# A change to a kernel

A Trainium2 kernel in raw Bass. Each change is traced through the code before it is run; then its result is given, and at the end why.

## The inputs

From the reference program:

~~~python
D_MODEL = 1024
BATCH = 1
SEQ = 1024
DEPTH = 1
DEC_BATCH = 8
DEC_SEQ = 1
PAST_LEN = 8192
PAGE_SIZE = 128
EPS = 1e-6
POOL_GROUPS = 4
POOL_IN = D_MODEL // 2
POOL_GC = POOL_IN // POOL_GROUPS
POOL_OUT_GC = D_MODEL // POOL_GROUPS
POOL_WINDOWS = (2, 4, 8, 16)
POOL_HIST = max(POOL_WINDOWS) - 1
RET_HEADS = 4
RET_DK = D_MODEL // 8
RET_DV = D_MODEL // RET_HEADS
RET_CHUNK = 128
ROPE_BASE = 10000.0
N_GROUPS = 4
EXPERTS_PER_GROUP = 8
N_EXPERTS = N_GROUPS * EXPERTS_PER_GROUP
TOP_K_EXPERT = 2
D_EXPERT = D_MODEL // 4
MOE_BLOCK = 128
QK_W = RET_HEADS * RET_DK
V_W = RET_HEADS * RET_DV
IN_SPLITS = (POOL_IN, POOL_IN + QK_W, POOL_IN + 2 * QK_W, POOL_IN + 2 * QK_W + V_W, POOL_IN + 2 * QK_W + V_W + D_MODEL)
IN_WIDTH = POOL_IN + 2 * QK_W + V_W + 2 * D_MODEL
kernel_name = 'hybrid_pool_retention_hmoe_step'
_drawn_inputs = setup_inputs
def setup_inputs(seed: int = 0) -> dict:
    key = jax.random.key(seed)
    ks = jax.random.split(key, 18)
    def nrm(k, shape, scale):
        return jax.random.normal(k, shape, jnp.float32) * scale
    return {
        'x_prompt': nrm(ks[0], (BATCH, SEQ, D_MODEL), 1.0),
        'x_sample': nrm(ks[1], (DEC_BATCH, DEC_SEQ, D_MODEL), 1.0),
        'state_pool': nrm(ks[2], (DEPTH, DEC_BATCH, POOL_HIST, POOL_IN), 1.0),
        'state_ret': nrm(ks[3], (DEPTH, DEC_BATCH, RET_HEADS, RET_DK, RET_DV), 0.5),
        'g_mix': 1.0 + nrm(ks[4], (DEPTH, D_MODEL), 0.05),
        'w_in': nrm(ks[5], (DEPTH, D_MODEL, IN_WIDTH), D_MODEL ** -0.5),
        'w_pool': nrm(ks[6], (DEPTH, POOL_GROUPS, POOL_GC, POOL_OUT_GC), POOL_GC ** -0.5),
        'pool_scale': 1.0 + nrm(ks[7], (DEPTH, D_MODEL), 0.1),
        'ret_gn': 1.0 + nrm(ks[8], (DEPTH, D_MODEL), 0.05),
        'w_out': nrm(ks[9], (DEPTH, D_MODEL, D_MODEL), D_MODEL ** -0.5),
        'g_ffn': 1.0 + nrm(ks[10], (DEPTH, D_MODEL), 0.05),
        'w_grp': nrm(ks[11], (DEPTH, D_MODEL, N_GROUPS), D_MODEL ** -0.5),
        'w_exp': nrm(ks[12], (DEPTH, D_MODEL, N_GROUPS, EXPERTS_PER_GROUP), D_MODEL ** -0.5),
        'w1': nrm(ks[13], (DEPTH, N_EXPERTS, D_MODEL, D_EXPERT), D_MODEL ** -0.5),
        'w3': nrm(ks[14], (DEPTH, N_EXPERTS, D_MODEL, D_EXPERT), D_MODEL ** -0.5),
        'w2': nrm(ks[15], (DEPTH, N_EXPERTS, D_EXPERT, D_MODEL), D_EXPERT ** -0.5),
        'g_final': 1.0 + nrm(ks[16], (D_MODEL,), 0.05),
    }
def setup_inputs(seed=0):
    import zlib
    import numpy as np
    out = dict(_drawn_inputs(seed))
    spreads = {}
    factors = {}
    for name, (base, spread) in spreads.items():
        noise = np.random.default_rng([zlib.crc32(name.encode()), seed]).standard_normal(out[name].shape)
        drawn = base * np.exp(spread * noise) if base else spread * noise
        out[name] = __import__('jax').numpy.asarray(drawn.astype(out[name].dtype))
    for name, factor in factors.items():
        out[name] = (out[name] * factor).astype(out[name].dtype)
    return out
~~~

## The kernel

This version passes the check below. Parts that the changes do not touch are left out, as marked.

~~~python
from contextlib import ExitStack
import numpy as np
import concourse.bass as bass
from concourse import mybir
F32 = mybir.dt.float32
F32R = mybir.dt.float32r
BF16 = mybir.dt.bfloat16
I32 = mybir.dt.int32
ALU = mybir.AluOpType
ACT = mybir.ActivationFunctionType
AX = mybir.AxisListType.X
P = 128
D = 1024
KT = D // P
SEQ, NB, NTOK = 1024, 8, 1032
NT = 9
CH = SEQ // P
TC = NTOK // 3
H = 4
DV = 256
# ... lines 21 to 25 left out
NE, EPG, FE = 32, 8, 256
SPILL = 16
NBLK = NE + SPILL
SLOTS = 3
# ... lines 30 to 32 left out
def shape_constants():
# ... lines 34 to 43 left out
    scale = P ** -0.5
# ... lines 45 to 81 left out
class Region:
    def __init__(self, nc, start, size):
        self.nc, self.at, self.end, self.where = nc, start, start + size, {}
    def place(self, name, shape, dtype):
        t = self.nc.alloc_sbuf_tensor_at(name, list(shape), dtype, offset=self.at)
        self.where[name] = self.at
        self.at += -(-int(np.prod(shape[1:])) * 4 // 32) * 32
        assert self.at <= self.end, (name, self.at - self.end)
        return t
class Steps:
    def __init__(self, eng, sem, carrier=None):
        self.eng, self.sem, self.carrier, self.base, self.n = eng, sem, carrier, 0, 0
    def do(self, ins):
        ins.then_inc(self.sem, 1)
        self.n += 1
        self.eng.wait_ge(self.sem, self.base + self.n)
        if self.carrier is not None:
            self.eng.sem_inc(self.carrier, 1)
# ... lines 100 to 121 left out
def step_kernel(nc, x_prompt, x_sample, state_pool, state_ret, g_mix, w_in, w_pool, pool_scale, ret_gn,
                w_out, g_ffn, w_grp, w_exp, w1, w3, w2, g_final, c_cs, c_hc, c_misc,
                y_prompt, y_sample, pool_p, ret_p, pool_s, ret_s):
    w_in = w_in[0].rearrange("(k p) n -> p k n", p=P)
    w_out = w_out[0].rearrange("(k p) n -> p k n", p=P)
    x_p = x_prompt[0]
# ... lines 128 to 134 stand in the diff
        banks = [ctx.enter_context(nc.psum_tensor(f"bank{i}", [P, 512], F32)) for i in range(8)]
        base = -(-nc.sbuf_base // 32) * 32
        size = (nc.sbuf_top - base) // 32 * 32
        ctx.enter_context(nc.sbuf_tensor("arena", [P, size // 4], F32))
        whole = Region(nc, base, size)
# ... lines 140 to 144 left out
        at_W = whole.at
# ... lines 146 to 183 left out
        x2 = rh.place("x2", [P, NT, D], F32)
# ... lines 185 to 191 left out
        rc = Region(nc, at_small, whole.end - at_small)
        xr = [rc.place(f"x_again{i}", [P, D], F32) for i in range(2)]
        h2 = [rc.place(f"h2_{i}", [P, D], F32) for i in range(2)]
        h2T = [rc.place(f"h2T{i}", [P, KT, P], F32) for i in range(2)]
        junk_c = rc.place("junk_c", [P, D], F32)
        gffn_b = rc.place("gffn_b", [P, D], F32)
        wr = rc.place("w_router", [P, KT, 36], F32)
        pick_s = rc.place("pick_scratch", [P, 48], F32)
        wide = rc.place("wide", [P, NE], F32)
        tmp_pos = rc.place("tmp_pos", [P, 2, NE], F32)
        gffn8 = rc.place("gffn8", [P, P], F32)
        planes = nc.alloc_sbuf_tensor_at("planes", [P, NT, 2, 2, NE], BF16, offset=rc.at)
        rc.at += NT * 2 * 2 * NE * 2
        slot_hot = nc.alloc_sbuf_tensor_at("slot_hot", [P, NT, 2, P], BF16, offset=rc.at)
        rc.at += NT * 2 * P * 2
        rc.at = max(rc.at, at_small + 4 * (3 * D + 2 * D + 4 * D + 4 * FE + 5 * FE))
        vec = rc.place("vec", [P, 8, NT], F32)
        e4 = rc.place("e4", [P, NT, 4], F32)
        pair_w = rc.place("pair_w", [P, NT, 2], F32)
# ... lines 211 to 218 stand in the diff
        rc.at += NT * NE * 2
        before_b = nc.alloc_sbuf_tensor_at("before_b", [P, NT + 1, NE], BF16, offset=rc.at)
        rc.at += (NT + 1) * NE * 2
        count_b = nc.alloc_sbuf_tensor_at("count_b", [P, 2, P], BF16, offset=rc.at)
        rc.at += 2 * P * 2
# ... lines 224 to 231 left out
        rs_ = Region(nc, rm.where[f"w13_{SLOTS - 1}"], 4 * 2 * KT * FE)
        ov_wide = rs_.place("ov_wide", [P, NE, 8], F32)
        ov_w = rs_.place("ov_w", [P, SPILL, NE], F32)
        ov_tmp = rs_.place("ov_tmp", [P, 2 * NT, NE], F32)
        ov_t8 = rs_.place("ov_t8", [P, 2 * NT, 8], F32)
# ... lines 237 to 244 stand in the diff
        w2_hi = rr.place("w2_hi", [P, 4, 512], F32R)
        rx = Region(nc, at_small, whole.end - at_small)
        xg = [rx.place(f"xg{i}", [P, D], F32) for i in range(SLOTS)]
        yb = [rx.place(f"y{i}", [P, D], F32) for i in range(2)]
        xT = [[rx.place(f"xT_{n}{i}", [P, KT, P], F32R) for n in ("hi", "lo")] for i in range(2)]
        aT = [[rx.place(f"aT_{n}{i}", [P, 2, P], F32R) for n in ("hi", "lo")] for i in range(2)]
        sig = [rx.place(f"sig{i}", [P, FE], F32) for i in range(2)]
# ... lines 252 to 259 stand in the diff
        HX, TX = 27, 36
        STAT, MEAN, VAR, GUESS, HALF, TMP, NOW, GCOL, EPSC, GFCOL = 48, 54, 55, 56, 57, 58, 60, 72, 80, 84
# ... lines 262 to 277 left out
        const_in = [sem("const_in_a"), sem("const_in_b")]
        rows_in = [sem(f"rows_in{t}") for t in range(NT)]
        raw_in = [sem(f"raw_in{i}") for i in range(3)]
        misc_in = sem("misc_in")
        gains_in = sem("gains_in")
        wvg_in = [sem(f"wvg_in{j}") for j in range(3)]
        ss_in = [sem(f"sample_state_in{i}") for i in range(2)]
        ss_out = [sem(f"sample_state_out{i}") for i in range(2)]
        st_out, u_out, fixed_out = sem("state_out"), sem("u_out"), sem("fixed_out")
        wo_in = [sem(f"w_out_in{k}") for k in range(3, KT)]
# ... lines 288 to 293 stand in the diff
        xg_in = [sem(f"xg_in{i}") for i in range(SLOTS)]
        part_out = [sem(f"part_out{i}") for i in range(SLOTS)]
        y_out = sem("y_out")
        mix_out = [sem(f"mixed_out{i}") for i in range(2)]
        by_pe = {n: sem(n) for n in (
# ... lines 299 to 302 left out
        by_act = {n: sem(n) for n in (
            "sq_done", "h_hi", "w_hi", "u_ev", "hist_ev", "ut_ev", "kz_ev", "v_ev", "sig_done",
            "m_hi", "sq2_done", "h2a_ev", "exp_done", "up_hi", "down_hi", "xT_hi_ev", "sig2_done", "aT_hi_ev",
            "y_ev", "sq3_done",
            "root_done", "root2_done", "root3_done")}
        by_dve = {n: sem(n) for n in (
# ... lines 309 to 318 stand in the diff
        steps_dve, steps_f, steps_front = sem("steps_dve"), sem("steps_f"), sem("steps_front")
        steps_c, steps_gate, steps_spill = sem("steps_c"), sem("steps_gate"), sem("steps_spill")
        carrier = {n: sem(f"carry_{n}") for n in ("pool", "sp", "dve")}
# ... lines 322 to 324 left out
        def after(n):
            return max(n, 0) + 1 if isinstance(n, int) else n + 1
        def carried(eng, who):
            eng.sem_inc(carrier[who], 1)
# ... lines 329 to 343 left out
        def is_first(t, n):
            return isinstance(t, int) and t < n
# ... lines 346 to 381 left out
        ROUND = 2 * SLOTS
# ... lines 383 to 391 left out
        def uses(s, g):
            return 2 * g + s // SLOTS + 1
        MAIN_USES = [len(range(s, NE, SLOTS)) for s in range(SLOTS)]
# ... lines 395 to 399 left out
        def spilled(eng, step, build=None):
            eng.wait_ge(S["spill_known"], after(1))
            many = eng.value_load(spill[0:1, 2 * SPILL:2 * SPILL + 1], min_val=0, max_val=SPILL)
            with eng.If(many > 0):
                if build is not None:
                    build()
                eng.wait_ge(S["spill_built"], after(1))
                with eng.Fori(0, SPILL) as i:
                    live = eng.value_load(spill[0:1, bass.ds(i, 1)], min_val=0, max_val=1)
                    with eng.If(live > 0):
                        step(NE + i, i)
                    eng.nop()
                eng.nop()
        ORDER = [CH] + list(range(CH))
        def rows_of(n):
# ... lines 415 to 424 stand in the diff
                sp.wait_ge(S["ct_mm"], after(2 * (t - 1)))
            sp.wait_ge(mix_out[s], 16 * ((5 - s) * (H - 1) + 1) + 16 * (t // 2))
            if t == CH:
                sp.dma_start(mi[s][0:NB, :], mixed_d[SEQ:NTOK, :]).then_inc(mi_in[s], 16)
            else:
                sp.dma_start(mi[s][:, :], mixed_d[t * P:(t + 1) * P, :]).then_inc(mi_in[s], 16)
        def load_x(sp, t):
# ... lines 432 to 434 left out
            if t == CH:
                sp.dma_start(xr[s][0:NB, :], x_s).then_inc(xr_in[s], 16)
# ... lines 437 to 450 left out
        def stage_c_sp(sp):
            sp.wait_ge(S["sum_done"], after(9 * H))
            sp.dma_start(gffn_b[:, :], g_ffn[0:1, :].to_broadcast([P, D])).then_inc(route_in, 16)
# ... lines 454 to 478 left out
            sp.dma_start(gfin_b[:, :], g_final.unsqueeze(0).to_broadcast([P, D])).then_inc(gains_in, 16)
# ... lines 480 to 482 left out
            def more(b, i):
                sp.wait_ge(S["down_used"], after(4 * b))
                carried(sp, "sp")
                e = sp.value_load(spill[0:1, bass.ds(i + SPILL, 1)], min_val=0, max_val=NE - 1)
                up_weights(sp, e, 0)
                down_weights(sp, e, 0)
            spilled(sp, more)
# ... lines 490 to 498 stand in the diff
                    sp.wait_ge(S["y_done"], after(n + 1 + half.start // 512))
                    sp.dma_start(dst[:, half], x2[rows_of(n), t, half]).then_inc(y_out, 16)
            sp.wait_ge(y_out, 16 * (NT + 1))
        def stage_c_act(act):
            act.wait_ge(S["v_mm"], after(9 * H))
            round_wout_rest(act, range(3, 4))
            def high(t):
                s = t % 2
                for b in range(2):
                    act.wait_ge(S["ct_mm"], after(2 * t + b + 1))
                    act.wait_ge(S["w_mm"], after(t - 1))
                    act.activation(mT[s][0][:, 4 * b:4 * b + 4, :].rearrange("p k n -> p (k n)"), banks[b][:, :],
                                   ACT.Copy).then_inc(S["m_hi"], 1)
# ... lines 512 to 533 left out
            def up_high(b, s, g, k):
                if k == 0:
                    act.wait_ge(w13_in[s % SLOTS], 32 * uses(s, g))
# ... lines 537 to 539 left out
                act.activation(hi, whole_w, ACT.Copy).then_inc(S["up_hi"], 1)
            def down_high(b, slot, used, j):
                if j == 0:
                    act.wait_ge(w2_in[slot], 16 * used)
                act.wait_ge(S["down_used"], after(4 * (b - 1) + j + 1))
                whole_w, hi, _ = down_piece(slot, j)
                act.activation(hi, whole_w, ACT.Copy).then_inc(S["down_hi"], 1)
            def x_high(b, s2):
                for n in range(2):
# ... lines 549 to 551 left out
                    act.activation(xT[s2][0][:, 4 * n:4 * n + 4, :].rearrange("p k n -> p (k n)"), banks[n][:, :],
                                   ACT.Copy).then_inc(S["xT_hi_ev"], 1)
            def sigmoid(b, s2):
                act.wait_ge(S["up_used"], after(KT * (b + 1)))
                act.wait_ge(S["a_done"], after(b - 1))
                act.activation(sig[s2][:, :], banks[2 + s2][:, 0:FE], ACT.Sigmoid).then_inc(S["sig2_done"], 1)
            def a_high(b, s2):
                act.wait_ge(S["at_mm"], after(b + 1))
                act.wait_ge(S["down_used"], after(4 * (b - 1)))
# ... lines 561 to 570 stand in the diff
            def step_m(b, s, g):
                last = isinstance(b, int) and b == NE - 1
                if not last:
# ... lines 574 to 597 left out
            def more(b, i):
                act.wait_ge(w13_in[0], 32 * (MAIN_USES[0] + i + 1))
                for k in range(KT):
                    act.wait_ge(S["up_used"], after(KT * (b - 1) + k + 1))
                    whole_w, hi, _ = up_piece(0, k)
                    act.activation(hi, whole_w, ACT.Copy).then_inc(S["up_hi"], 1)
# ... lines 604 to 608 left out
                for s in range(1, SLOTS):
                    act.wait_ge(part_out[s], 16 * MAIN_USES[s])
                act.wait_ge(part_out[0], 16 * (MAIN_USES[0] + i))
                y_out_of_psum(b, 0)
            spilled(act, more)
# ... lines 614 to 620 stand in the diff
                for a, b in NORM_GROUPS:
                    if b == n + 1:
                        act.wait_ge(S["sq3_done"], after(b))
# ... lines 624 to 628 left out
        def stage_c_pe(pe, last_samples):
            pe.wait_ge(S["sig_done"], after(9 * H))
            def mixed_over(t):
                s = t % 2
                for b in range(2):
# ... lines 634 to 636 left out
                    for j in range(4):
                        mm = pe.transpose(banks[b][:, j * P:(j + 1) * P], mi[s][:, (4 * b + j) * P:(4 * b + j + 1) * P],
                                          ident)
                    mm.then_inc(S["ct_mm"], 1)
            def out_product(t, ks):
# ... lines 642 to 645 left out
                for k in ks:
                    if t == 0:
                        pe.wait_ge(S["w_lo"], after(WOUT0 + (2 * k + 2 if k < 3 else 4 + k)))
                    for xi, wi in ((0, 0), (0, 1), (1, 0)):
                        for n in range(2):
                            mm = pe.matmul(banks[4 - 2 * s + n][:, :], mT[s][xi][:, k, :],
# ... lines 652 to 657 left out
            def x2_over(t, b):
# ... lines 659 to 664 left out
                for j in range(4):
                    k = 4 * b + j
                    mm = pe.transpose(out[:, j * P:(j + 1) * P], x2[:, t, k * P:(k + 1) * P], ident)
                mm.then_inc(S["t2_mm"], 1)
            def router(t):
# ... lines 670 to 675 left out
                for k in range(KT):
                    mm = pe.matmul(banks[7][:, at:at + 36], h2T[t % 2][:, k, :], wr[:, k, :], start=(k == 0),
                                   stop=(k == KT - 1))
                mm.then_inc(S["l_mm"], 1)
            def count(t):
# ... lines 681 to 683 left out
                mm = pe.matmul(banks[7][:, at:at + NE], count_b[:, 0, :], both_b[:, t, :], start=True, stop=(t == 0))
                if t > 0:
                    pe.wait_ge(S["before_done"], after(t))
                    mm = pe.matmul(banks[7][:, at:at + NE], count_b[:, 1, :], before_b[:, t, :], start=False, stop=True)
                mm.then_inc(S["count_mm"], 1)
            def listing(t):
                pe.wait_ge(S["hot_done"], after(t + 1))
                for j in range(2):
                    for a in range(2):
                        mm = pe.matmul(banks[2][:, 0:NE], slot_hot[:, t, j, :], planes[:, t, a, j, :],
# ... lines 694 to 731 left out
            pe.matmul(banks[7][:, TOTAL:TOTAL + NE], count_b[:, 1, :], before_b[:, NT, :], start=True, stop=True)\
                .then_inc(S["count_mm"], 1)
# ... lines 734 to 740 stand in the diff
                pe.wait_ge(xg_in[slot], 16 * used)
                view = xg[slot][:, :].rearrange("p (d k) -> p k d", k=KT)
                for n in range(2):
                    pe.wait_ge(S["xT_lo_ev"], after(2 * (b - 1) + n + 1))
                    for j in range(4):
                        mm = pe.transpose(banks[n][:, j * P:(j + 1) * P], view[:, 4 * n + j, :], ident)
                    mm.then_inc(S["xt2_mm"], 1)
            def up(b, slot, s2):
                pe.wait_ge(S["a_done"], after(b - 1))
                out = banks[2 + s2][:, :].rearrange("p (j f) -> p j f", j=2)
                for k in range(KT):
                    if k % 4 == 0:
                        pe.wait_ge(S["xT_lo_ev"], after(2 * b + k // 4 + 1))
                    pe.wait_ge(S["up_lo"], after(KT * b + k + 1))
                    _, hi, lo = up_piece(slot, k)
                    mm = three(pe, out, [t[:, k, :] for t in xT[s2]], [hi, lo], k == 0, k == KT - 1)
                    mm.then_inc(S["up_used"], 1)
            def a_over(b, s2):
                pe.wait_ge(S["a_done"], after(b + 1))
                pe.wait_ge(S["aT_lo_ev"], after(b))
                view = aa[s2][:, :].rearrange("p (f i) -> p i f", i=2)
                for i in range(2):
                    mm = pe.transpose(banks[4][:, i * P:(i + 1) * P], view[:, i, :], ident)
                mm.then_inc(S["at_mm"], 1)
            def down(b, slot, s2):
                pe.wait_ge(S["aT_lo_ev"], after(b + 1))
                pe.wait_ge(S["y_ev"], after(2 * b))
                for j in range(4):
                    pe.wait_ge(S["down_lo"], after(4 * b + j + 1))
                    _, hi, lo = down_piece(slot, j)
# ... lines 771 to 778 stand in the diff
                    down(b - 1, (s - 1) % SLOTS, (s - 1) % 2)
                a_over(b, s % 2)
# ... lines 781 to 797 left out
        def stage_c_dve(dve):
# ... lines 799 to 804 left out
            def along(v, n):
                return v.unsqueeze(2).to_broadcast([P, v.shape[1], n])
# ... lines 807 to 811 left out
            def norm(t):
# ... lines 813 to 899 left out
            dve.wait_ge(S["list_mm"], after(1))
            do(dve.tensor_scalar(idx_pair[:, 0:NE], banks[2][:, 0:NE], 4096.0, None, ALU.add))
            do(dve.tensor_scalar(idx_tok[:, 0:NE], idx_pair[:, 0:NE], 1, None, ALU.logical_shift_right))
            dve.sem_inc(S["routed"], 1)
# ... lines 904 to 908 left out
            def pair_weights():
                total, pg, e12 = vec[:, 2, :], vec[:, 7, :], vec[:, 6, :]
                dve.wait_ge(S["exp_done"], after(2))
                dve.tensor_reduce(pg, e4[:, :, :], AX, ALU.add)
                do(dve.tensor_scalar(total, e12, 1.0, None, ALU.add))
                dve.reciprocal(pg, pg)
# ... lines 915 to 920 stand in the diff
                dve.wait_ge(S["up_hi"], after(KT * b + k + 1))
                whole_w, hi, lo = up_piece(slot, k)
                dve.tensor_tensor(lo, whole_w, hi, ALU.subtract).then_inc(S["up_lo"], 1)
            def down_low(b, slot, j):
                dve.wait_ge(S["down_hi"], after(4 * b + j + 1))
                whole_w, hi, lo = down_piece(slot, j)
                dve.tensor_tensor(lo, whole_w, hi, ALU.subtract).then_inc(S["down_lo"], 1)
            def x_low(b, s2):
                for n in range(2):
                    dve.wait_ge(S["xT_hi_ev"], after(2 * b + n + 1))
                    hi, lo = (t[:, 4 * n:4 * n + 4, :].rearrange("p k n -> p (k n)") for t in xT[s2])
                    dve.tensor_tensor(lo, banks[n][:, :], hi, ALU.subtract).then_inc(S["xT_lo_ev"], 1)
            def gate(b, s2):
                steps_g.round_(start, b, 1)
                dve.wait_ge(S["sig2_done"], after(b + 1))
                dve.wait_ge(S["a_done"], after(b))
                steps_g.do(dve.tensor_tensor(act1[:, :], banks[2 + s2][:, 0:FE], sig[s2][:, :], ALU.mult))
                dve.wait_ge(S["at_mm"], after(b - 1))
                dve.tensor_tensor(aa[s2][:, :], banks[2 + s2][:, FE:2 * FE], act1[:, :], ALU.mult)\
                    .then_inc(S["a_done"], 1)
            def a_low(b, s2):
                dve.wait_ge(S["aT_hi_ev"], after(b + 1))
                hi, lo = (t[:, :, :].rearrange("p i n -> p (i n)") for t in aT[s2])
                dve.tensor_tensor(lo, banks[4][:, 0:2 * P], hi, ALU.subtract).then_inc(S["aT_lo_ev"], 1)
            def step_m(b, s, g):
                last = isinstance(b, int) and b == NE - 1
                if not last:
# ... lines 948 to 953 stand in the diff
                    x_low(b + 1, (s + 1) % 2)
# ... lines 955 to 964 stand in the diff
            dve.wait_ge(S["count_mm"], after(NT + 1))
            thr = misc[:, THR:THR + 8]
            st.do(dve.tensor_tensor(ov_wide[:, :, :], along(banks[7][:, TOTAL:TOTAL + NE], 8),
                                    thr.unsqueeze(1).to_broadcast([P, NE, 8]), ALU.is_gt))
            st.do(dve.tensor_reduce(ov_vec[:, 0, 0:1], ov_wide[:, :, :].rearrange("p e k -> p (e k)"), AX, ALU.add))
            dve.tensor_copy(spill[:, 2 * SPILL:2 * SPILL + 1], ov_vec[:, 0, 0:1]).then_inc(S["spill_known"], 1)
            def spill_list():
# ... lines 972 to 985 left out
                st.do(dve.tensor_tensor(blk, blk, q, ALU.add))
                st.do(dve.tensor_scalar(q, q, 1.0, None, ALU.min))
                st.do(dve.tensor_tensor(blk, blk, q, ALU.mult))
                hot = ov_planes[:, :, 0:SPILL]
                st.do(dve.tensor_tensor(hot, iota[:, 1:SPILL + 1].unsqueeze(1).to_broadcast([P, 2 * NT, SPILL]),
# ... lines 991 to 996 stand in the diff
                                        along(iota[:, 0:SPILL], NE), ALU.is_le))
                st.do(dve.tensor_reduce(ov, ov_w[:, :, :], AX, ALU.add) if NE == SPILL else
                      dve.tensor_reduce(ov[:, 0:SPILL], ov_w[:, :, :], AX, ALU.add))
                st.do(dve.tensor_scalar(spill[:, SPILL:2 * SPILL], ov[:, 0:SPILL], NE - 1.0, None, ALU.min))
# ... lines 1001 to 1006 stand in the diff
                st.do(dve.tensor_tensor(idx_pair[:, NE:NBLK], gap, pair, ALU.add))
                st.do(dve.tensor_scalar(idx_tok[:, NE:NBLK], idx_pair[:, NE:NBLK], 1, None, ALU.logical_shift_right))
                dve.sem_inc(S["spill_built"], 1)
            def more(b, i):
                for k in range(KT):
                    up_low(b, 0, k)
                x_low(b, 0)
                gate(b, 0)
                a_low(b, 0)
                for j in range(4):
# ... lines 1017 to 1029 stand in the diff
                    dve.scalar_tensor_tensor(out=x2[r, t, half], in0=x2[r, t, half], scalar=small[r, RS + n:RS + n + 1],
                                             in1=gfin_b[r, half], op0=ALU.mult, op1=ALU.mult)\
# ... lines 1032 to 1040 stand in the diff
                else:
                    scale_rows(n)
        def stage_c_pool(pool):
            for t in range(NT):
                s = t % 2
# ... lines 1046 to 1095 stand in the diff
            for s in range(SLOTS):
                pool.wait_ge(part_out[s], 16 * MAIN_USES[s])
            pool.sem_inc(S["parts_ready"], 1)
        @block.sync
        def _(sp):
            begin(sp, by_sp)
            def load_tile(t):
                sp.dma_start(xall[:, t, :], x_p[t * P:(t + 1) * P, :]).then_inc(rows_in[t], 16)
# ... lines 1104 to 1118 left out
            sp.dma_start(xall[0:P - NB, CH, :], x_p[LAST:SEQ, :]).then_inc(rows_in[CH], 16)
            sp.dma_start(xall[P - NB:P, CH, :], x_s).then_inc(rows_in[CH], 16)
# ... lines 1121 to 1124 left out
            for j in range(3):
                col = (1536, 2560, 3584)[j]
                sp.dma_start(wvg_raw[:, j, :, :], w_in[:, :, col:col + DV]).then_inc(wvg_in[j], 16)
            sp.dma_start(gn_b[:, :], ret_gn[0:1, :].to_broadcast([P, D])).then_inc(gains_in, 16)
# ... lines 1129 to 1214 left out
        def _(act):
# ... lines 1216 to 1223 left out
            def high_group(g, ks):
                at = group_cols(g)
                for k in ks:
                    act.wait_ge(S["xt_mm"], after(KT * g + k + 1))
                    act.activation(hT[0][:, k, at], turned(g, k)[:, 0:at.stop - at.start], ACT.Identity,
                                   scale=small[:, GCOL + k:GCOL + k + 1]).then_inc(S["h_hi"], 1)
# ... lines 1230 to 1261 left out
            def head(h, first, last):
# ... lines 1263 to 1293 left out
                for c in range(NT):
# ... lines 1295 to 1300 left out
                    act.activation(kz[c % 2][lo:P, :], banks[4][lo:P, 0:P], ACT.Copy if c == CH else ACT.Identity,
                                   scale=P ** -0.5 if c == CH else head_col(0)).then_inc(S["kz_ev"], 1)
# ... lines 1303 to 1324 left out
        def _(pe):
# ... lines 1326 to 1328 left out
            def h_over(g):
                for ks in (range(0, 6), range(6, KT)):
                    for t in range(3 * g, 3 * g + 3) if g < 2 else (CH, 6, 7):
# ... lines 1332 to 1334 left out
                        for k in ks:
                            pe.wait_ge(S["h_lo"], after(KT * g + k - 5))
                            mm = pe.transpose(turned(g, k)[:, at:at + P], xall[:, t, k * P:(k + 1) * P], ident)
                            if t % 3 == 2 if g < 2 else t == 7:
                                mm.then_inc(S["xt_mm"], 1)
            def attend_samples(h, n):
                def grow(g):
                    pe.wait_ge(S["s_upd"], after(4 * h + g - 1))
                    for i in range(2):
                        mm = pe.matmul(banks[2 + g % 2][:, i * DV:(i + 1) * DV], kblk[Q3:P, 2 * g + i, :],
                                       vb[0][Q3:P, :], start=True, stop=True)
                    mm.then_inc(S["skv_mm"], 1)
                def read(g):
                    pe.wait_ge(S["s_upd"], after(4 * h + g + 1))
                    for i in range(2):
                        b = 2 * g + i
                        mm = pe.matmul(banks[6][Q3:P, 0:DV], qm[:, b, :], sst[g % 2][:, i, :],
# ... lines 1352 to 1366 left out
            def first_products():
                for i, (j, tc) in enumerate(FIRST):
# ... lines 1369 to 1376 left out
                    for k in range(KT):
# ... lines 1378 to 1381 left out
                        mm = three(pe, out, [w[:, j, k, :] for w in wuqk],
# ... lines 1383 to 1388 left out
            def head(h, first):
                if first:
                    first_products()
                for n in range(9 if not first else 0):
# ... lines 1393 to 1403 left out
                    for k in range(KT):
                        mm = three(pe, out, [w[:, j, k, :] for w in wuqk],
# ... lines 1406 to 1704 left out
                    pool.tensor_tensor(mixed[s][:, :], onorm[:, :], pgate[:, :], ALU.add).then_inc(S["sum_done"], 1)
# ... lines 1706 to 1733 left out
        args.append(nc.dram_tensor(name, a.shape, _mybir.dt.from_np(a.dtype), kind="ExternalInput").ap())
# ... lines 1735 to 1739 left out
~~~

## The check

Each version is built for the chip and then run in the instruction-level simulator with its race detector on. The run must end, and the outputs must be finite and agree with the reference within bounds. A version can fail by a data race, a semaphore race, a deadlock, NaN or inf, wrong values, a read of memory that it has not written, or a refusal by the build. The simulator fills memory that was never written with NaN and refuses most reads of bytes that still belong to an earlier tile. The race detector takes semaphore waits and drains, with what follows from them, as order. Queue order serves between TensorE's matmuls and transposes, except in the row-tile case below; on another engine it does not order a compute instruction's write after an earlier compute instruction's read, whatever the distance. It also counts as data races, when nothing orders them, two engines on one PSUM bank and 32-partition quadrant, reads included; two matmuls from different row tiles of one tiling mode into one bank and quadrant; and two Pool instructions in which different Q7 cores both read or both write the same 16 partitions, the cores being counted from each operand's start partition. A wait on an engine's compute instruction covers its earlier compute instructions. Most reads of SBUF or PSUM bytes last written under another tensor's name are refused, padding included.

## Change 1, to the kernel above

~~~diff
--- before.py
+++ after.py
@@ -128,7 +128,7 @@
     x_s = x_sample.rearrange("b o d -> (b o) d")
     mixed_d = nc.dram_tensor("mixed_d", [NTOK, D], F32).ap()
     h2_d = nc.dram_tensor("h2_d", [NTOK, D], F32).ap()
-    part_d = nc.dram_tensor("part_d", [2 * NTOK, D], F32).ap()
+    sum_d = nc.dram_tensor("sum_d", [NTOK, D], F32).ap()
     with ExitStack() as ctx:
         def sem(name):
             return ctx.enter_context(nc.semaphore(name))
@@ -211,8 +211,12 @@
         idx_tok = rc.place("idx_tok", [P, NBLK], I32)
         idx_pair = rc.place("idx_pair", [P, NBLK], I32)
         spill = rc.place("spill", [P, 2 * SPILL + 1], I32)
-        icol = [rc.place(f"icol{i}", [P, 1], I32) for i in range(SLOTS)]
-        jcol = [rc.place(f"jcol{i}", [P, 1], I32) for i in range(SLOTS)]
+        icol = [rc.place(f"icol{i}", [P, 1], I32) for i in range(2 * SLOTS)]
+        slot_w = rc.place("slot_w", [P, NBLK], F32)
+        w_split = rc.place("w_split", [P, 2 * NT, 3], F32)
+        w_rest = rc.place("w_rest", [P, 2 * NT], F32)
+        w_bf = nc.alloc_sbuf_tensor_at("w_bf", [P, 2 * NT], BF16, offset=rc.at)
+        rc.at += -(-2 * NT * 2 // 32) * 32
         chosen = rc.place("chosen", [P, 2 * NT, NE], F32)
         pos = rc.place("pos", [P, 2 * NT], F32)
         both_b = nc.alloc_sbuf_tensor_at("both_b", [P, NT, NE], BF16, offset=rc.at)
@@ -237,8 +241,8 @@
         ov_vec = rs_.place("ov_vec", [P, 8, NBLK], F32)
         ov_hot = nc.alloc_sbuf_tensor_at("ov_hot", [P, 2 * NT, P], BF16, offset=rs_.at)
         rs_.at += 2 * NT * P * 2
-        ov_planes = nc.alloc_sbuf_tensor_at("ov_planes", [P, 2 * NT, 3 * SPILL], BF16, offset=rs_.at)
-        rs_.at += 2 * NT * 3 * SPILL * 2
+        ov_planes = nc.alloc_sbuf_tensor_at("ov_planes", [P, 2 * NT, 6 * SPILL], BF16, offset=rs_.at)
+        rs_.at += 2 * NT * 6 * SPILL * 2
         assert rs_.at <= rs_.end
         rr = Region(nc, at_rest, at_hT + 2 * KT * NTOK * 4 - at_rest)
         w13_hi = rr.place("w13_hi", [P, KT, 2, FE], F32R)
@@ -252,8 +256,7 @@
         act1 = rx.place("act1", [P, FE], F32)
         aa = [rx.place(f"a{i}", [P, FE], F32) for i in range(2)]
         assert rx.at <= rc.where["vec"], (rx.at, rc.where["vec"])
-        rf = Region(nc, at_W, 2 * 3 * KT * (P + DV) * 4)
-        parts = [rf.place(f"parts{i}", [P, 2, D], F32) for i in range(NT)]
+        w_planes = nc.alloc_sbuf_tensor_at("w_planes", [P, 2 * NT, 3, NE], BF16, offset=rx.where["y1"])
         gfin_b = rc.place("gfin_b", [P, D], F32)
         junk_f = rc.place("junk_f", [P, D], F32)
         SS, MS, RS = 0, 9, 18
@@ -288,6 +291,7 @@
         mi_in = [sem(f"mixed_in{i}") for i in range(2)]
         xr_in = [sem(f"x_again_in{i}") for i in range(2)]
         h2_out = [sem(f"h2_out{i}") for i in range(2)]
+        x2_out = sem("x2_out")
         route_in = sem("router_weights_in")
         w13_in = [sem(f"w13_in{i}") for i in range(SLOTS)]
         w2_in = [sem(f"w2_in{i}") for i in range(SLOTS)]
@@ -309,10 +313,10 @@
             "zeroed", "normed", "g_col", "now_ready", "h_lo", "w_lo", "qk_ev", "wp_ready", "pool_ready", "scm_done", "qx_done",
             "state_new", "rstd_done", "o_used", "on_ready", "pg_ready", "kblk_done", "qm_done", "s_upd",
             "m_lo", "x2_done", "h2_done", "h2b_ev", "wr_done", "exp_ready", "chosen_done", "before_done",
-            "hot_done", "routed", "spill_known", "spill_hot", "spill_built", "up_lo", "down_lo", "xT_lo_ev", "a_done", "aT_lo_ev", "x3_done",
+            "hot_done", "routed", "spill_known", "spill_hot", "spill_built", "up_lo", "down_lo", "xT_lo_ev", "a_done", "aT_lo_ev", "slot_w",
             "y_done")}
         by_pool = {n: sem(n) for n in (
-            "sgn_done", "sum_done", "icol_done", "jcol_done",
+            "sgn_done", "sum_done", "icol_done",
             "parts_ready")}
         by_sp = {n: sem(n) for n in ("head_stored",)}
         S = {**by_pe, **by_act, **by_dve, **by_pool, **by_sp}
@@ -415,10 +419,9 @@
             return slice(0, NB if ORDER[n] == CH else P)
         def halves_of(n):
             return (slice(0, D),) if n < NT - 1 else (slice(0, 512), slice(512, D))
-        NORM_GROUPS = ((0, 6), (6, 8), (8, 9))
-        TAIL = [("add", n) for n in range(7)] + [("norm", 0)] + [("scale", n) for n in range(3)] \
-            + [("add", 7), ("add", 8), ("norm", 1)] + [("scale", n) for n in (3, 4)] + [("norm", 2)] \
-            + [("scale", n) for n in range(5, 9)]
+        NORM_GROUPS = ((0, 2), (2, 5), (5, 9))
+        TAIL = [step for g, (a, b) in enumerate(NORM_GROUPS)
+                for step in [("norm", g)] + [("scale", n) for n in range(a, b)]]
         def load_mixed(sp, t):
             s = t % 2
             if t >= 2:
@@ -490,9 +493,7 @@
             sp.wait_ge(S["parts_ready"], after(1))
             for n, t in enumerate(ORDER):
                 r = rows_of(n)
-                sp.dma_start(parts[n][r, :, :].rearrange("p j n -> p (j n)"),
-                             part_d[2 * t * P:2 * (t * P + r.stop), :].rearrange("(p j) n -> p (j n)", j=2))\
-                    .then_inc(rows_in[n], 16)
+                sp.dma_start(x2[r, t, :], sum_d[t * P:t * P + r.stop, :]).then_inc(rows_in[n], 16)
             for n, t in enumerate(ORDER):
                 dst = y_prompt[0, t * P:(t + 1) * P, :] if t < CH else y_sample.rearrange("b o d -> (b o) d")
                 for half in halves_of(n):
@@ -561,10 +562,12 @@
                 act.activation(aT[s2][0][:, :, :].rearrange("p i n -> p (i n)"), banks[4][:, 0:2 * P], ACT.Copy)\
                     .then_inc(S["aT_hi_ev"], 1)
             def y_out_of_psum(b, s2):
+                if is_first(b, 1):
+                    act.wait_ge(S["slot_w"], after(1))
                 act.wait_ge(S["down_used"], after(4 * (b + 1)))
                 for n in range(2):
-                    act.activation(yb[s2][:, n * 512:(n + 1) * 512], banks[5 + n][:, :], ACT.Copy)\
-                        .then_inc(S["y_ev"], 1)
+                    act.activation(yb[s2][:, n * 512:(n + 1) * 512], banks[5 + n][:, :], ACT.Identity,
+                                   scale=slot_w[:, bass.ds(b, 1)]).then_inc(S["y_ev"], 1)
             def y_stored(b, s, g):
                 if not is_first(b, 2):
                     act.wait_ge(part_out[(s - 2) % SLOTS], 16 * uses(s - 2, g))
@@ -614,7 +617,7 @@
             act.activation(small[:, EPSC + 1:EPSC + 2], small[:, EPSC:EPSC + 1], ACT.Sqrt)
             for n in range(NT):
                 r = rows_of(n)
-                act.wait_ge(S["x3_done"], after(n + 1))
+                act.wait_ge(rows_in[n], 48 if n == CH else 32)
                 act.wait_ge(S["sq3_done"], after(n))
                 act.activation(junk_f[r, :], x2[r, ORDER[n], :], ACT.Square, scale=D ** -0.5,
                                accum_out=small[r, SS + n:SS + n + 1]).then_inc(S["sq3_done"], 1)
@@ -734,7 +737,7 @@
             def spill_list():
                 pe.wait_ge(S["spill_hot"], after(1))
                 for i in range(2 * NT):
-                    mm = pe.matmul(banks[0][:, 0:3 * SPILL], ov_hot[:, i, :], ov_planes[:, i, :], start=(i == 0),
+                    mm = pe.matmul(banks[0][:, 0:6 * SPILL], ov_hot[:, i, :], ov_planes[:, i, :], start=(i == 0),
                                    stop=(i == 2 * NT - 1))
                 mm.then_inc(S["spill_mm"], 1)
             def x_over(b, slot, used):
@@ -771,8 +774,17 @@
                     mm = three(pe, banks[5 + j // 2][:, :], [t[:, j % 2, :] for t in aT[s2]], [hi, lo], j % 2 == 0,
                                j % 2 == 1)
                     mm.then_inc(S["down_used"], 1)
+            def weight_list():
+                pe.wait_ge(S["hot_done"], after(NT + 1))
+                for i in range(2 * NT):
+                    mm = pe.matmul(banks[7][:, 0:3 * NE], slot_hot[:, i // 2, i % 2, :],
+                                   w_planes[:, i, :, :].rearrange("p a e -> p (a e)"), start=(i == 0),
+                                   stop=(i == 2 * NT - 1))
+                mm.then_inc(S["list_mm"], 1)
             def step_m(b, s, g):
                 up(b, s % SLOTS, s % 2)
+                if is_first(b, 1):
+                    weight_list()
                 if not (isinstance(b, int) and b == NE - 1):
                     x_over(b + 1, (s + 1) % SLOTS, uses(s + 1, g))
                 if not is_first(b, 1):
@@ -915,6 +927,23 @@
                 do(dve.reciprocal(total, total))
                 do(dve.tensor_tensor(pair_w[:, :, 0], pg, total, ALU.mult))
                 do(dve.tensor_tensor(pair_w[:, :, 1], pair_w[:, :, 0], e12, ALU.mult))
+            def weight_planes():
+                flat = pair_w[:, :, :].rearrange("p t j -> p (t j)")
+                high, mid, low = (w_split[:, :, i] for i in range(3))
+                b0 = w_bf[:, :]
+                do(dve.tensor_copy(b0, flat))
+                do(dve.tensor_copy(high, b0))
+                do(dve.tensor_tensor(w_rest[:, :], flat, high, ALU.subtract))
+                do(dve.tensor_copy(b0, w_rest[:, :]))
+                do(dve.tensor_copy(mid, b0))
+                do(dve.tensor_tensor(low, w_rest[:, :], mid, ALU.subtract))
+                dve.tensor_tensor(w_planes[:, :, :, :], chosen[:, :, :].unsqueeze(2).to_broadcast([P, 2 * NT, 3, NE]),
+                                  w_split[:, :, :].unsqueeze(3).to_broadcast([P, 2 * NT, 3, NE]), ALU.mult)\
+                    .then_inc(S["hot_done"], 1)
+            def slot_weights():
+                dve.wait_ge(S["list_mm"], after(2))
+                dve.tensor_reduce(slot_w[:, 0:NE], banks[7][:, 0:3 * NE].rearrange("p (a e) -> p e a", a=3), AX, ALU.add)\
+                    .then_inc(S["slot_w"], 1)
             steps_g = Steps(dve, steps_gate)
             start = 0
             def up_low(b, slot, k):
@@ -948,6 +977,8 @@
                     for k in range(6):
                         up_low(b + 1, (s + 1) % SLOTS, k)
                 gate(b, s % 2)
+                if is_first(b, 1):
+                    slot_weights()
                 if not last:
                     for k in range(6, KT):
                         up_low(b + 1, (s + 1) % SLOTS, k)
@@ -955,10 +986,13 @@
                 a_low(b, s % 2)
                 for j in range(4):
                     down_low(b, s % SLOTS, j)
-            for k in range(KT):
+            for k in range(4):
+                up_low(0, 0, k)
+            pair_weights()
+            weight_planes()
+            for k in range(4, KT):
                 up_low(0, 0, k)
             x_low(0, 0)
-            pair_weights()
             blocks(dve, step_m)
             st = Steps(dve, steps_spill)
             dve.wait_ge(S["down_used"], after(4 * (NE - 2)))
@@ -991,6 +1025,9 @@
                                         along(blk, SPILL), ALU.is_equal))
                 st.do(dve.tensor_tensor(ov_planes[:, :, SPILL:2 * SPILL], hot, along(misc[:, PAIR:PAIR + 2 * NT], SPILL),
                                         ALU.mult))
+                for i in range(3):
+                    st.do(dve.tensor_tensor(ov_planes[:, :, (3 + i) * SPILL:(4 + i) * SPILL], hot,
+                                            along(w_split[:, :, i], SPILL), ALU.mult))
                 dve.tensor_tensor(ov_planes[:, :, 2 * SPILL:3 * SPILL], hot, along(misc[:, TILE:TILE + 2 * NT], SPILL),
                                   ALU.mult).then_inc(S["spill_hot"], 1)
                 st.do(dve.tensor_tensor(ov_w[:, :, :], ovend.unsqueeze(1).to_broadcast([P, SPILL, NE]),
@@ -1001,6 +1038,8 @@
                 st.do(dve.tensor_scalar(spill[:, 0:SPILL], iota[:, 0:SPILL], ovend[:, NE - 1:NE], None, ALU.is_lt))
                 dve.wait_ge(S["spill_mm"], after(1))
                 gap, pair = ov_vec[:, 0, 0:SPILL], ov_vec[:, 7, 0:SPILL]
+                st.do(dve.tensor_reduce(slot_w[:, NE:NBLK], banks[0][:, 3 * SPILL:6 * SPILL]
+                                        .rearrange("p (a e) -> p e a", a=3), AX, ALU.add))
                 st.do(dve.tensor_scalar(gap, banks[0][:, 0:SPILL], -4096.0, 4096.0, ALU.mult, ALU.add))
                 st.do(dve.tensor_scalar(pair, banks[0][:, 2 * SPILL:3 * SPILL], 2.0 * P, None, ALU.mult))
                 st.do(dve.tensor_tensor(pair, pair, banks[0][:, SPILL:2 * SPILL], ALU.add))
@@ -1017,13 +1056,6 @@
                     down_low(b, 0, j)
             spilled(dve, more, spill_list)
             many = Steps(dve, steps_f)
-            def add_parts(n):
-                r, t = rows_of(n), ORDER[n]
-                dve.wait_ge(rows_in[n], 48 if n == CH else 32)
-                many.do(dve.scalar_tensor_tensor(out=x2[r, t, :], in0=parts[n][r, 0, :], scalar=pair_w[r, t, 0:1],
-                                                 in1=x2[r, t, :], op0=ALU.mult, op1=ALU.add))
-                dve.scalar_tensor_tensor(out=x2[r, t, :], in0=parts[n][r, 1, :], scalar=pair_w[r, t, 1:2],
-                                         in1=x2[r, t, :], op0=ALU.mult, op1=ALU.add).then_inc(S["x3_done"], 1)
             def scale_rows(n):
                 r, t = rows_of(n), ORDER[n]
                 for half in halves_of(n):
@@ -1032,9 +1064,7 @@
                         .then_inc(S["y_done"], 1)
             dve.wait_ge(gains_in, 32)
             for kind, n in TAIL:
-                if kind == "add":
-                    add_parts(n)
-                elif kind == "norm":
+                if kind == "norm":
                     a, b = NORM_GROUPS[n]
                     dve.wait_ge(S["root3_done"], after(n + 1))
                     many.do(rsqrt_columns(many, dve, *(small[:, at + a:at + b] for at in (SS, MS, HX, RS, TX))))
@@ -1046,50 +1076,53 @@
                 pool.wait_ge(S["h2_done"], after(t + 1))
                 if t == CH:
                     pool.dma_start(h2_d[SEQ:NTOK, :], h2[s][0:NB, :]).then_inc(h2_out[s], 16)
+                    pool.dma_start(sum_d[SEQ:NTOK, :], x2[0:NB, t, :]).then_inc(x2_out, 16)
                 else:
                     pool.dma_start(h2_d[t * P:(t + 1) * P, :], h2[s][:, :]).then_inc(h2_out[s], 16)
+                    pool.dma_start(sum_d[t * P:(t + 1) * P, :], x2[:, t, :]).then_inc(x2_out, 16)
             pool.wait_ge(h2_out[0], 16 * 5)
             pool.wait_ge(h2_out[1], 16 * 4)
             pool.wait_ge(S["x2_done"], after(2 * NT))
             pool.wait_ge(S["routed"], after(1))
-            def gather(b, slot, used):
+            def gather(b, slot, used, index):
                 if not is_first(b, SLOTS):
                     pool.wait_ge(xg_in[slot], 16 * (used - 1))
                     carried(pool, "pool")
                     pool.wait_ge(S["xt2_mm"], after(2 * (b - SLOTS + 1)))
                     carried(pool, "pool")
-                pool.tensor_copy(icol[slot][:, :], idx_tok[:, bass.ds(b, 1)]).then_inc(S["icol_done"], 1)
+                pool.tensor_copy(index[:, :], idx_tok[:, bass.ds(b, 1)]).then_inc(S["icol_done"], 1)
                 pool.wait_ge(S["icol_done"], after(b + 1))
                 carried(pool, "pool")
                 pool.indirect_dma_start(
                     out=xg[slot][:, :], out_offset=None, in_=h2_d,
-                    in_offset=bass.IndirectOffsetOnAxis(ap=icol[slot][:, :], axis=0),
+                    in_offset=bass.IndirectOffsetOnAxis(ap=index[:, :], axis=0),
                     bounds_check=NTOK - 1, oob_is_err=False).then_inc(xg_in[slot], 16)
-            def scatter(b, slot, used, s2):
-                if not is_first(b, SLOTS):
-                    pool.wait_ge(part_out[slot], 16 * (used - 1))
+            def scatter(b, slot, used_by_last, s2, index):
+                if is_first(b, 1):
+                    pool.wait_ge(x2_out, 16 * NT)
+                else:
+                    pool.wait_ge(part_out[(slot - 1) % SLOTS], 16 * used_by_last)
                     carried(pool, "pool")
-                pool.tensor_copy(jcol[slot][:, :], idx_pair[:, bass.ds(b, 1)]).then_inc(S["jcol_done"], 1)
-                pool.wait_ge(S["jcol_done"], after(b + 1))
-                carried(pool, "pool")
                 pool.wait_ge(S["y_ev"], after(2 * b + 2))
                 carried(pool, "pool")
                 pool.indirect_dma_start(
-                    out=part_d, out_offset=bass.IndirectOffsetOnAxis(ap=jcol[slot][:, :], axis=0),
+                    out=sum_d, out_offset=bass.IndirectOffsetOnAxis(ap=index[:, :], axis=0),
                     in_=yb[s2][:, :], in_offset=None,
-                    bounds_check=2 * NTOK - 1, oob_is_err=False).then_inc(part_out[slot], 16)
+                    bounds_check=NTOK - 1, oob_is_err=False, compute_op=ALU.add).then_inc(part_out[slot], 16)
             def step_m(b, s, g):
-                gather(b, s % SLOTS, uses(s, g))
+                gather(b, s % SLOTS, uses(s, g), icol[s])
                 if not is_first(b, SLOTS):
-                    scatter(b - SLOTS, s % SLOTS, uses(s - SLOTS, g), (s - SLOTS) % 2)
+                    scatter(b - SLOTS, s % SLOTS, uses(s - SLOTS - 1, g), (s - SLOTS) % 2, icol[(s - SLOTS) % ROUND])
             blocks(pool, step_m)
             for b in range(NE - SLOTS, NE):
-                scatter(b, b % SLOTS, MAIN_USES[b % SLOTS], b % 2)
+                scatter(b, b % SLOTS, (b - 1) // SLOTS + 1, b % 2, icol[b % ROUND])
             def more(b, i):
                 pool.wait_ge(S["xt2_mm"], after(2 * b))
                 carried(pool, "pool")
-                gather(b, 0, MAIN_USES[0] + i + 1)
-                scatter(b, 0, MAIN_USES[0] + i + 1, 0)
+                for s in range(SLOTS):
+                    pool.wait_ge(part_out[s], 16 * MAIN_USES[s])
+                gather(b, 0, MAIN_USES[0] + i + 1, icol[0])
+                scatter(b, 0, MAIN_USES[SLOTS - 1], 0, icol[0])
                 pool.wait_ge(part_out[0], 16 * (MAIN_USES[0] + i + 1))
                 carried(pool, "pool")
             spilled(pool, more)
~~~

### Trace

1. Hunks in order.
   - `part_d` becomes `sum_d` [1032, 1024].
   - `icol` grows to 6 tiles and `jcol` goes. `slot_w`, `w_split`, `w_rest` and `w_bf` are new.
   - `ov_planes` goes from 3 to 6 groups.
   - `parts` goes, and `w_planes` is laid on the bytes of `y1`.
   - Semaphores: `x2_out` and `slot_w` are added; `x3_done` and `jcol_done` go.
   - The tail loses its "add" steps, and `NORM_GROUPS` changes.
   - SP reloads `x2` from `sum_d`.
   - ACT scales y by `slot_w`, and waits `rows_in[n]` in the tail.
   - PE gains `weight_list` (bank 7, columns 0:96) and a wider spill product in bank 0.
   - DVE gains `weight_planes` and `slot_weights`.
   - Pool stores `x2` to `sum_d`, scatters with add, and uses six index tiles.

2. `sum_d` base. The store of `x2[:, t, :]` follows `S["h2_done"]` for tile t, a DVE count. The h2 of a tile is made from its `x2`, and the wait covers DVE's earlier instructions. Nine stores each add 16, and `pool.wait_ge(x2_out, 16 * NT)` before scatter 0 needs all 144. No intermediate count is used, so the several stores in flight on one semaphore are harmless.

3. Accumulation order. The Trainium skill's DMA page says that an accumulate beside another write of the same bytes loses data. Are the scatters serial?
   - b=1 (step 4): `uses(0, 0)`=1, so part_out[0]>=16, which is scatter 0.
   - b=13 (step 16, s=4, g=2): `uses(0, 2)`=5, slot 0, which is block 12, its fifth use.
   - s=0, g=2 (b=9): `uses(-4, 2)`=4+(-2)+1=3, slot 2, which is block 8, its third use.
   - Tail b=29, 30, 31: (b-1)//3+1 = 10, 10, 11 on slots 1, 2, 0, the right blocks.
   - Spill waits 11, 11, 10 uses, then its own.

   Every scatter follows completion of the one before. The index rows are unique, since a token's two experts differ. An empty slot holds pair 4096, so token 2048, above 1031 and skipped.

4. `icol` reuse. At step b, gather rewrites icol[b%6], last read by scatter b-6. Scatter b-5, issued at step b-2, waited for that one. Gather b-6 was waited for through `xg_in` at step b-3. This closes.

5. Reload and tail. `parts_ready` follows all scatters. rows_in[n] held 16 (32 for n=8), so 32 and 48 are the totals after the reload. DVE's scaling follows `root3_done`, which follows the ACT reads. The groups (0,2), (2,5), (5,9) cover nine columns; TX ends at 45, below 48.

6. Spill space. In bytes: 1024+2048+2304+576+1536+4608+3456 = 15552, within 16384. Bank 0 columns 0:96 are written together by one group. `slot_w[:, NE:NBLK]` is reduced before `spill_built`, which ACT waits for. This closes.

7. `weight_planes` inputs. `pair_w` is now read on all 128 rows, tile 8's unused ones included. PE already transposes `x2[:, t, ...]` on all rows, and `router` multiplies the result, so those need finite values; the code in `norm` is left out. The 3 free dimensions of the product (18, 3, 32) fit the DVE. `hot_done` reaches 9+1, and PE waits `after(NT + 1)`. `list_mm` gets its second increment, which DVE waits for. The column `TOTAL` in bank 7 is left out, so whether columns 0:96 spare it cannot be settled.

8. Is `w_planes` free memory? Offsets from at_small: xg 0..12288, y0 ..16384, y1 16384..20480. `w_planes` is 18*3*32*2 = 3456 bytes, inside y1. In `rc` those bytes are h2T0, finished with before routing. ACT's y writes to y1 come at block 1, after `act.wait_ge(S["slot_w"], after(1))` at block 0, and slot_w follows `list_mm`. This closes.

9. `weight_list` also reads `slot_hot`, whose last reader used to be `listing`. Do its bytes survive until step 0 of the blocks? In `rc`: xr 8192, h2 to 16384, h2T to 24576, junk_c to 28672, gffn_b to 32768, w_router 1152 to 33920, pick 192 to 34112, wide 128 to 34240, tmp_pos 256 to 34496, gffn8 512 to 35008, planes 2304 to 37312, slot_hot 4608 to 41920.
   In `rx`: y1 ends at 20480; xT, 4*4096, to 36864; aT, 4*1024, to 40960; sig0 40960..41984.
   So slot_hot lies under aT and under sig0. The 960 bytes from 40960 are part of entry i=14 and all of i=15 to 17.

10. Who writes these first?
    - aT0: `a_high(0)` waits `at_mm`, and PE issues `a_over(0)` after `weight_list`. TensorE completes matmuls in program order, so aT closes.
    - sig0: `sigmoid(0)` waits `act.wait_ge(S["up_used"], after(KT * (b + 1)))`, the eight increments of `up(0)`, and an `a_done` that is met at once.

    PE's order is `up(b, ...)` and only then `weight_list()`. The eighth up_used therefore comes before any of the eighteen list products, and neither wait inside sigmoid covers them. ACT may write sig0 while PE still has to load entries 14 to 17 as stationary operand.

11. Could another ACT wait cover it? `x_high(1)` waits for `xt2_mm` of block 1, which PE issues after `weight_list`; placed before `sigmoid(0)` it would order the pair. ACT's lines 574 to 597 are left out. The DVE step beside it runs `gate(b)`, which needs `sig2_done`, before `x_low(b + 1)`, which needs `xT_hi_ev`. That matches sigmoid first and x_high later, but does not prove it. `slot_w` is waited for only in `y_out_of_psum`, after the sigmoid in the data flow.

12. Deadlock check. `pair_weights` moved ahead of `up_low` k=4..7 and waits `exp_done`. `sigmoid(0)` needs up(0), which needs all `up_lo`. The visible `up_high` waits on weights, not on `up_lo` of its block; the place of the Exp is left out. No cycle is visible.

13. Weighing. The scatters, index tiles, tail and spill close. The standing fault is the late read of `slot_hot` against ACT's write of `sig[0]` on the same SBUF bytes, 40960..41920. It depends on the hidden ACT order, which the DVE order suggests is sigmoid first. Eighteen products are still pending when the sigmoid may start, so the pair is unordered and would be reported as a data race. A refused read of sig0's bytes under slot_hot's name is the other way the same fault could show. The forecast is a data race.

Verdict before the run: it fails with a data race (chance of passing: 27 in 100).

### Result

The version read memory that it had not written, or went out of bounds.

~~~text
RuntimeError: Attempt to read data for sbuf tensor slot_hot_141 (id: 99) accessed memory that's potentially conflicting with
  - sig0_197 (line 86, 
~~~

## Trying a fix

Steps 9 to 11 found this fault. The refused read of slot_hot_141 is weight_list loading entries 14 to 17, and sig0_197 is the tensor that sigmoid(0) writes over them, released by up(0). The message is cut after "line 86,". The list must precede up(0).

~~~diff
--- before.py
+++ after.py
@@ -783,7 +783,7 @@
                 mm.then_inc(S["list_mm"], 1)
             def step_m(b, s, g):
-                up(b, s % SLOTS, s % 2)
                 if is_first(b, 1):
                     weight_list()
+                up(b, s % SLOTS, s % 2)
                 if not (isinstance(b, int) and b == NE - 1):
                     x_over(b + 1, (s + 1) % SLOTS, uses(s + 1, g))
~~~

The eighth up_used of block 0 now follows all eighteen list products, so the wait in sigmoid(0) covers their reads. No new cycle arises: up(0) already needed up_lo of k=4, which DVE issues after weight_planes. No count or space changes. Two left-out points remain the risk: whether bank 7 columns 0:96 spare TOTAL, and whether pair_w is finite on tile 8's unused rows. They weigh moderately against a pass. Chance of passing: 69 in 100.

The patched version passed the check.

The pass confirms that the new order closes the refused read and exposes no second fault; the patched version was not run on a chip. The patch cures the fault. It adds no wait of `up(0)` for `weight_planes`: DVE issues `x_low(0, 0)` after `weight_planes()`, and the first product of `up(0)` already waited for its `xT_lo_ev`. "The list must precede up(0)" is too strong: a wait in `sigmoid(0)` for the second `list_mm` increment would also order the write after the reads.

## Why change 1 failed

The deciding rule is the check's: most reads of bytes last written under another tensor's name are refused. Before the change the last read of `slot_hot` was in `listing`. DVE's `list_mm` wait, `routed` and the gather put that ahead of every block.

A chip could be harmed too (not run): where the sigmoid's write lands first, sigmoid values enter the slot weights, since engines synchronise only through semaphores.

The trace in hindsight. Steps 9 and 10 reached the exact pair and bytes, and the recount agrees. Step 13 rightly found the pair unordered, but went wrong in "would be reported as a data race". It kept the refused read only as "the other way the same fault could show", without following the timing.

The printed code favoured that refusal. DVE issues `weight_planes()` before `x_low(0, 0)`, and the first product of `up(0)` waits for `xT_lo_ev` from `x_low(0, 0)`, so PE's `hot_done` wait is already met when `up(0)` ends. The list then starts beside the sigmoid, but fourteen products precede the first one touching the shared bytes. The sigmoid's write therefore likely lands first, and the later read meets another tensor's name.

Step 7 left open whether columns 0:96 of bank 7 spare `TOTAL`, and whether tile 8's unused rows are finite. The patched version keeps both as they were and its outputs agreed with the reference, so neither showed as a fault there. Step 12 ended on "No cycle is visible"; the patched version, which differs only in the order of `weight_list()` and `up(0)`, ran to the end. The counts in steps 3, 5 and 6 hold.

To carry over. When a change adds a later read of a buffer whose bytes another layout reuses, list every overlaid tensor and the wait of its first writer against the new read. Where the writer likely runs before that read, a refused read under the old name can come instead of a race report, as here.
